# A change to a kernel

A Trainium2 kernel in Tile. Each change is traced through the code before it is run; then its result is given, and at the end why.

## The inputs

From the reference program:

~~~python
D_MODEL = 1024
BATCH = 1
SEQ = 256
DEPTH = 2
RET_HEADS = 4
RET_HEAD_DIM = 64
RET_WIDTH = RET_HEADS * RET_HEAD_DIM
RET_CHUNK = 128
SSM_GROUP_CH = 16
SSM_GROUPS = 16
SSM_WIDTH = SSM_GROUPS * SSM_GROUP_CH
SSM_STATE = 64
MLA_HEADS = 4
MLA_NOPE = 128
MLA_ROPE = 64
MLA_V = 128
MLA_QK = MLA_NOPE + MLA_ROPE
MLA_WIDTH = MLA_HEADS * MLA_V
MLA_Q_RANK = 256
MLA_KV_RANK = 128
ATTN_BLOCK = 128
D_MIX = RET_WIDTH + SSM_WIDTH + MLA_WIDTH
ROPE_DIM = 64
ROPE_BASE = 10000.0
D_FF = 3584
N_EXPERTS = 8
TOP_K = 2
MOE_BLOCK = 128
N_DENSE = (DEPTH + 1) // 2
N_MOE = DEPTH // 2
EPS = 1e-6
NEG_INF = -1e30
IN_SPLITS = (RET_WIDTH, RET_WIDTH, RET_WIDTH, RET_WIDTH, SSM_WIDTH, MLA_Q_RANK, MLA_KV_RANK, MLA_ROPE)
IN_COLS = sum(IN_SPLITS)
kernel_name = 'hybrid_retnet_s5_mla_moe_block'
~~~

The reference program's inputs, by name, type and shape:

~~~text
x: float32 [1, 256, 1024]
c: float32 [1, 1024]
positions: int32 [1, 256]
ada_w: float32 [2, 1024, 6144]
ada_b: float32 [2, 6144]
norm_pre_mix: float32 [2, 1024]
norm_post_mix: float32 [2, 1024]
norm_pre_ffn: float32 [2, 1024]
norm_post_ffn: float32 [2, 1024]
w_in: float32 [2, 1024, 1728]
ret_norm: float32 [2, 256]
ssm_a_re: float32 [2, 16, 64]
ssm_a_im: float32 [2, 16, 64]
ssm_b_re: float32 [2, 16, 64, 16]
ssm_b_im: float32 [2, 16, 64, 16]
ssm_c_re: float32 [2, 16, 16, 64]
ssm_c_im: float32 [2, 16, 16, 64]
ssm_d: float32 [2, 16, 16]
ssm_log_dt: float32 [2, 16]
ssm_glu_w: float32 [2, 256, 256]
ssm_glu_b: float32 [2, 256]
ssm_norm: float32 [2, 256]
mla_q_norm: float32 [2, 256]
mla_w_uq: float32 [2, 256, 768]
mla_kv_norm: float32 [2, 128]
mla_w_ukv: float32 [2, 128, 1024]
mla_norm: float32 [2, 512]
w_out: float32 [2, 1024, 1024]
ffn_w_gate: float32 [1, 1024, 3584]
ffn_w_up: float32 [1, 1024, 3584]
ffn_w_down: float32 [1, 3584, 1024]
moe_router: float32 [1, 1024, 8]
moe_w_gate: float32 [1, 8, 1024, 3584]
moe_w_up: float32 [1, 8, 1024, 3584]
moe_w_down: float32 [1, 8, 3584, 1024]
~~~

## The kernel

This version passes the check below. Parts that the changes do not touch are left out, as marked.

~~~python
import math
from contextlib import ExitStack
import numpy as np
import concourse.bass as bass
import concourse.tile as tile
from concourse import mybir
import concourse._compat as _compat
def _quiet(msg, *args, **kwargs):
    pass
_compat.warn_once_per_call_stack = _quiet
_compat.log.warn_once_per_call_stack = _quiet
F32 = mybir.dt.float32
F32R = mybir.dt.float32r
I32 = mybir.dt.int32
U32 = mybir.dt.uint32
AF = mybir.ActivationFunctionType
OP = mybir.AluOpType
AX = mybir.AxisListType
L = 2
D = 1024
DFF = 3584
NE = 8
EPS = 1e-6
IN_COLS = 1728
TWO_PI = 2.0 * math.pi
# ... lines 26 to 28 left out
def _parts_of_two_pi():
    out, rest = [], TWO_PI
    for _ in range(3):
        e = math.floor(math.log2(rest))
        q = 2.0 ** (e - 8)
        c = math.floor(rest / q) * q
        out.append(c)
        rest -= c
    out.append(float(np.float32(rest)))
# ... lines 38 to 61 left out
PC_PRE_MIX, PC_PRE_FFN, PC_RET, PC_SSM, PC_QN, PC_KVN, PC_MLN, PC_GLB, PC_SSD, PC_ARE, PC_AIM, PC_LDT, PC_C, PC_N = (
# ... lines 63 to 65 left out
def lay_out(i):
    o = {'positions': i['positions'], 'k_const': shape_constants()}
    cols = lambda v: v.reshape(-1, 128).T
    pc = np.zeros((128, PC_N), np.float32)
    for off, v in ((PC_PRE_MIX, i['norm_pre_mix']), (PC_PRE_FFN, i['norm_pre_ffn']), (PC_RET, i['ret_norm']),
# ... lines 71 to 75 left out
        pc[:, off:off + v.shape[1]] = v
    o['k_par'] = pc
    s5 = np.zeros((L, 2, 64, 4, 8, 2, 16), np.float32)
    for j, v in enumerate((i['ssm_b_re'], i['ssm_b_im'])):
# ... lines 80 to 82 left out
    for j, v in enumerate((i['ssm_c_re'], i['ssm_c_im'])):
# ... lines 84 to 98 left out
    up = lambda v: v.reshape(-1, 2, 4, 128, 7, 512).transpose(0, 4, 1, 3, 2, 5).reshape(-1, 7, 2, 128, 2048)
    down = lambda v: v.reshape(-1, 7, 4, 128, 2, 512).transpose(0, 1, 4, 3, 2, 5).reshape(-1, 7, 2, 128, 2048)
    for a, b in (('f', 'ffn'), ('m', 'moe')):
        o[a + 'g'], o[a + 'u'], o[a + 'd'] = up(i[b + '_w_gate']), up(i[b + '_w_up']), down(i[b + '_w_down'])
# ... lines 103 to 122 left out
class Stream:
    def __init__(self, K, order=None):
        self.K, self.order, self.dry = K, order or [], order is None
        self.next, self.tiles, self.used = 0, {}, [0, 0, 0, 0]
    def pump(self):
        K = self.K
        while self.next < len(self.order):
            key, src, shapes, phase = self.order[self.next]
# ... lines 131 to 134 left out
            free = [n > u for n, u in zip((K.NS, K.NSY, K.NSX if phase == K.phase else 0), self.used)]
            if True in free:
                where = free.index(True)
                t = (K.stg, K.stgy, K.stgx)[where].tile([128, 2048], F32, name="st")
            elif K.once:
# ... lines 140 to 146 left out
            for k, n in shapes:
                views.append(t[:, o:o + k * n].rearrange("p (k n) -> p k n", n=n))
                o += k * n
            self.tiles[key] = (views, where)
            self.next += 1
    def get(self, key, src, *shapes):
        if self.dry:
            self.order.append((key, src, shapes, self.K.phase))
# ... lines 155 to 159 left out
        return key in self.tiles
    def done(self, key):
        if self.dry:
# ... lines 163 to 171 left out
class Kernel:
    NS = 5
    NSX = NSY = 0
    stgx = stgy = once = None
# ... lines 176 to 182 stand in the diff
        self.null = Null()
        self.tc = tc if order is not None else self.null
        nc = self.nc = self.tc.nc
        self.T, self.V, self.S, self.G = nc.tensor, nc.vector, nc.scalar, nc.gpsimd
        self.queue = []
# ... lines 188 to 193 stand in the diff
    def dump(self, name, ap):
        if name in self.dbg:
            self.nc.sync.dma_start(self.a['dbg_' + name], ap)
    def bank(self, tag):
        return self.psum.tile([128, 512], F32, name=tag, bufs={'a': 4, 'b': 3, 'd': 1}[tag])
# ... lines 199 to 202 left out
    def split_half(self, raw, j, E=None):
# ... lines 204 to 207 left out
        src = raw[:, j * k:(j + 1) * k]
        self.S.copy(hi, src)
        (E or self.V).tensor_sub(lo, src, hi.bitcast(F32))
        return hi, lo
# ... lines 212 to 222 stand in the diff
        self.parts.setdefault(key, []).append(self.split_half(self.stream.tiles[key][0][0], j, E))
        self.plive += 1
        self.pnext += 1
        if j:
            self.stream.done(key)
    def want(self, key, src, k, n):
        if self.stream.dry and key not in self.wanted:
            self.wanted.add(key)
            self.stream.get(key, src, (k, n))
            self.porder.append(key)
    def w_piece(self, key, src, k, n):
        if self.stream.dry:
            self.want(key, src, k, n)
            return self.null, self.null
        self.stream.pump()
        while len(self.parts.get(key, ())) < 2:
            self.emit_split()
        return tuple(Halves(v) for v in zip(*self.parts[key]))
    def w_done(self, key, ahead=9):
        if self.stream.dry:
            return
        self.plive -= len(self.parts.pop(key))
        if ahead:
            self.ahead(ahead)
    def w_half(self, key, ahead=9):
        if self.stream.dry:
# ... lines 249 to 251 left out
        if ahead:
            self.ahead(ahead)
    def rpow(self, out, src, scale, n):
        self.V.tensor_scalar(out, src, scale, EPS, op0=OP.mult, op1=OP.add)
        self.G.tensor_tensor(out, out, self.mhalf[:, :n], op=OP.pow)
    def rsq2(self, ss):
        self.V.scalar_tensor_tensor(ss[:, 0:1], ss[:, 0:1], EPS, ss[:, 1:2], op0=OP.add, op1=OP.add)
        self.G.tensor_tensor(ss[:, 0:1], ss[:, 0:1], self.mhalf[:, :1], op=OP.pow)
    def wkt(self, shape, name, dt=F32, bufs=None):
        b = 4
        for n in shape[1:]:
            b *= n
        if b > 8192:
            raise ValueError(name)
        for lim, tag in ((4096, "h8"), (2048, "f4"), (1024, "f2"), (512, "f1")):
            if b > lim:
                t = self.wk.tile([128, 2 * lim // 4], dt, name=name, tag=tag, bufs=self.SLOTS[tag])
                return self.shaped(t, shape)
        return self.wk.tile(shape, dt, name=name, bufs=bufs or 1)
    def shaped(self, t, shape):
# ... lines 272 to 277 left out
        elif len(shape) == 4:
            v = v.rearrange("p (a b c) -> p a b c", a=shape[1], b=shape[2])
        elif len(shape) == 5:
            v = v.rearrange("p (a b c d) -> p a b c d", a=shape[1], b=shape[2], c=shape[3])
        return v
    def setup(self):
# ... lines 284 to 286 left out
        pc = self.pc = cst.tile([128, PC_N], F32, name="pc")
        nc.sync.dma_start(pc, a['k_par'])
        nc.sync.dma_start(kc[:, :C_MID], a['k_const'][:, :C_MID])
        pos = self.pos = self.adp.tile([128, 2], I32, name="pos")
# ... lines 291 to 293 left out
        self.rs = [cst.tile([128, 2], F32, name=f"rs{t}") for t in range(2)]
# ... lines 295 to 304 left out
        self.S.activation(cs, pc[:, PC_C:PC_C + 8], AF.Silu)
        self.c32 = self.adp.tile([128, 8, 32], F32, name="c32")
        self.V.tensor_copy(self.c32, cs[:, :, None].to_broadcast([128, 8, 32]))
        self.ldt = pc[:, PC_LDT:PC_LDT + 16]
# ... lines 309 to 313 left out
    def rope_tables(self):
# ... lines 315 to 318 left out
        for t in range(2):
            self.V.tensor_scalar(ang[:, t], kc[:, C_INV:C_INV + 32], posf[:, t:t + 1], None, op0=OP.mult)
# ... lines 321 to 328 left out
        self.V.tensor_scalar(self.sin2[:, :, 0], sn, -1.0, None, op0=OP.mult)
        self.V.tensor_copy(self.sin2[:, :, 1], sn)
    def sincos(self, x, n, sn, cs):
        V = self.V
        k = self.wkt([128, 64], "sck")[:, :n]
        r = self.wkt([128, 64], "scr")[:, :n]
        V.tensor_scalar(k, x, 1.0 / TWO_PI, MAGIC, op0=OP.mult, op1=OP.add)
        V.tensor_scalar(k, k, MAGIC, None, op0=OP.subtract)
        V.scalar_tensor_tensor(r, k, -PI_PARTS[0], x, op0=OP.mult, op1=OP.add)
        for c in PI_PARTS[1:]:
            V.scalar_tensor_tensor(r, k, -c, r, op0=OP.mult, op1=OP.add)
# ... lines 340 to 342 left out
        V.scalar_tensor_tensor(k, r, -1.0, r, op0=OP.mult, op1=OP.max)
        V.tensor_scalar(k, k, -1.0, math.pi / 2, op0=OP.mult, op1=OP.add)
        self.S.activation(cs, k, AF.Sin)
    def pexp(self, out, x, tmp, n):
        self.G.tensor_tensor(out, self.ebase[:, :n], x, op=OP.pow)
        self.V.tensor_scalar(tmp, x, E_REST, 1.0, op0=OP.mult, op1=OP.add)
        self.V.tensor_mul(out, out, tmp)
    def load_layer(self, l, q):
        t = self.P[l] = self.s5p.tile([128, 4, 8, 32], F32, name="s5par")
        q.dma_start(t.rearrange("p a g h -> p (a g h)"), self.a['k_s5'][l])
    def load_bias(self, l, u):
        t = self.b4[l, u] = self.adp.tile([128, 512], F32, name="b4", bufs=2)
        self.nc.gpsimd.dma_start(t, self.a['ada_b'][l, u][:, None, :].to_broadcast([4, 32, 512]))
    def ada_steps(self, l, u):
        state = {}
        gs = slice(64 * (u - 1), 64 * u)
        def piece(k):
            def f():
                if k == 0:
                    state['p'] = self.bank("d")
                    if u == 0:
                        self.m4 = self.adp.tile([128, 512], F32, name="m4")
                        src = self.a['post_gain'][l]
                        self.nc.gpsimd.dma_start(self.m4, src[:, None, :].to_broadcast([4, 32, 512]))
                        if l == 0:
                            self.load_bias(0, 0)
                    if (l, u) != (L - 1, 2):
                        self.load_bias(*((l, u + 1) if u < 2 else (l + 1, 0)))
                key = ('ada', l, u, k)
                st, = self.stream.get(key, self.a['ada_w'][l, u, k], (1, 2048))
                for g in range(4):
                    self.T.matmul(state['p'][32 * g:32 * g + 32, :], self.c32[:, k, :],
                                  st[:, 0, g * 512:(g + 1) * 512], start=(k == 0), stop=(k == 7),
                                  skip_group_check=True)
                self.stream.done(key)
# ... lines 378 to 383 left out
        def fin():
# ... lines 385 to 390 left out
            def rowb(g0, name):
# ... lines 392 to 394 left out
                self.nc.gpsimd.dma_start(t, d.rearrange("a (o n) -> o (a n)", o=1).to_broadcast([128, 1024]))
                return t
            def put(key, g0, gain):
                t = self.cst.tile([128, 8], F32, name=key, bufs=2)
                tv, src = t.rearrange("p (g i) -> p g i", g=2), pcs[:, g0:g0 + 2]
                if gain is None:
                    self.V.tensor_copy(tv, src)
                else:
                    gn = self.pc[:, gain + 8 * l:gain + 8 * l + 8].rearrange("p (g i) -> p g i", g=2)
                    self.V.scalar_tensor_tensor(tv, src, 1.0, gn, op0=OP.add, op1=OP.mult)
# ... lines 405 to 408 left out
            elif u == 1:
# ... lines 410 to 417 left out
    def s5_prep(self, l, E, E2, E3):
        V, T, S, P = self.V, self.T, self.S, self.P[l]
        tl = lambda shape, name: self.s5p.tile(shape, F32, name=name)
        par = self.pc[:, PC_ARE:PC_ARE + 32].rearrange("p (c l g) -> p l c g", c=2, l=2)[:, l]
        n8 = lambda name, n=1: tl([128, n, 8], "s5" + name)
        bc = lambda v, n: v[:, None].to_broadcast([128, n] + list(v.shape[1:]))
        dt, pr, r, tmp = n8("dt"), n8("pr", 2), n8("r"), n8("tmp")
        self.pexp(dt[:, 0], self.ldt[:, 8 * l:8 * l + 8], tmp[:, 0], 8)
        V.tensor_mul(pr, par, dt.to_broadcast([128, 2, 8]))
        self.pexp(r[:, 0], pr[:, 0], tmp[:, 0], 8)
# ... lines 428 to 433 left out
        self.sincos(pr[:, 1], 8, pw(1)[:, 2, 1], pw(1)[:, 1, 1])
        V.tensor_mul(pw(1)[:, 1:3, 0], pw(1)[:, 1:3, 1], r.to_broadcast([128, 2, 8]))
        V.tensor_scalar(pw(1)[:, 0], pw(1)[:, 2], -1.0, None, op0=OP.mult)
        def cmul(o, x, y, q):
# ... lines 438 to 440 left out
            V.tensor_scalar(o[:, 0], o[:, 2], -1.0, None, op0=OP.mult)
# ... lines 442 to 450 left out
        V.tensor_scalar(xy[:, 2], pw(1)[:, 1, 0], -1.0, 1.0, op0=OP.mult, op1=OP.add)
# ... lines 452 to 459 left out
        V.tensor_scalar(F[:, 0], F[:, 2], -1.0, None, op0=OP.mult)
        yield
        bc2 = lambda v: v[:, :, :, None].to_broadcast([128, 2, 8, 32])
        rep2 = lambda v: bc(v, 2)
        sq = lambda: (tl([128, 2, 8, 32], "q1"), tl([128, 2, 8, 32], "q2"))
        bb = tl([128, 2, 8, 32], "bb")
        q1, q2 = sq()
        E.tensor_mul(q1, rep2(P[:, 0]), bc2(F[:, 1:3]))
        E.tensor_mul(q2, rep2(P[:, 1]), bc2(F[:, 0:2]))
        E.tensor_add(bb, q1, q2)
# ... lines 470 to 472 left out
        for c in range(2):
            for g4 in range(2):
# ... lines 475 to 477 left out
                for q, i, v in ((q1, 0, c), (q2, 1, 1 - c)):
                    E.tensor_mul(q, bb[:, i, None, gs].to_broadcast([128, 4, 4, 32]),
                                 LP[:, 1:5, v, gs][:, :, :, None].to_broadcast([128, 4, 4, 32]))
                (E.tensor_add if c else E.tensor_sub)(pre.rearrange("p g j h -> p j g h"), q1, q2)
# ... lines 482 to 488 left out
        for c in range(2):
            S.activation(CZ[:, c, 4], P[:, 2 + c], AF.Copy, scale=-1.0 if c else 1.0)
# ... lines 491 to 506 left out
        for g in range(8):
            h, gq = divmod(g, 4)
            for c in range(2):
                T.matmul(p[32 * gq:32 * gq + 32, h * 128:(h + 1) * 128], bb[:, c, g, :],
# ... lines 511 to 513 left out
        for h in range(2):
            V.scalar_tensor_tensor(TT[:, h, 3], self.kc[:, C_I32:C_I32 + 32],
                                   self.pc[:, PC_SSD + 2 * l + h:PC_SSD + 2 * l + h + 1], TT[:, h, 3],
# ... lines 517 to 559 left out
    def gain_x(self, p, k4, A, B):
        hf = self.wkt([128, 4, 128], "hf")
# ... lines 562 to 581 left out
    def enter(self, parts, A, B):
        self.end_post()
        hf = self.turn_h(0, A, B)
# ... lines 585 to 589 left out
    def end_post(self):
        if self.tail:
            self.drain(self.post(1, *self.tail))
# ... lines 593 to 597 left out
        self.T.matmul(out, xh, wh, start=start, stop=False, skip_group_check=True)
        self.T.matmul(out, xh, wl, start=False, stop=False, skip_group_check=True)
        self.T.matmul(out, xl, wh, start=False, stop=stop, skip_group_check=True)
    def rope(self, out, src, t, nh, tmp):
        V = self.V
# ... lines 603 to 608 left out
    def post(self, t, ys, gate, room=None):
        V, S = self.V, self.S
# ... lines 611 to 621 left out
        for h in range(2):
            xs = self.x[:, t, hs[h]]
# ... lines 624 to 632 left out
    def mixer(self, l, order, chains):
# ... lines 634 to 636 left out
        g = dict(P=self.ch_proj(l), S=self.ch_s5(l), M=self.ch_mla(l), R=self.ch_ret(l), O=self.ch_out(l),
                 B=self.ch_bg(), x=self.ch_ahead())
# ... lines 639 to 662 left out
        key = ('win', l, name)
        wh, wl = self.w_piece(key, self.a['win_' + name][l], k1 - k0, width)
# ... lines 665 to 670 left out
        V, S, T, G, wkt, m = self.V, self.S, self.T, self.G, self.wkt, self.m
# ... lines 672 to 677 left out
        wh, wl = self.w_piece(('win', l, 'u'), self.a['win_u'][l], 8, 256)
# ... lines 679 to 735 left out
    def ch_s5(self, l):
        V, S, T, wkt, m = self.V, self.S, self.T, self.wkt, self.m
# ... lines 738 to 770 left out
        st = wkt([128, 2, 8, 64], "st5")
# ... lines 772 to 782 left out
        for h in range(2):
# ... lines 784 to 786 left out
            for lag in range(4):
                for gq in range(4):
                    rs = slice(32 * gq, 32 * gq + 32)
# ... lines 790 to 793 left out
        for h in range(2):
            pv = ps[h][:, :256].rearrange("p (n j) -> p n j", j=4)
            for i in range(4):
                for c in range(2):
                    for gq in range(4):
                        rs = slice(32 * gq, 32 * gq + 32)
# ... lines 800 to 853 left out
    def ch_mla(self, l):
        V, S, T, wkt, m, kc = self.V, self.S, self.T, self.wkt, self.m, self.kc
# ... lines 856 to 930 left out
        for t in range(2):
# ... lines 932 to 934 left out
            for b in range(2):
                p = self.bank("b")
                rs = slice(64 * b, 64 * b + 64)
# ... lines 938 to 989 left out
    def ch_ret(self, l):
        V, S, T, wkt, m, kc = self.V, self.S, self.T, self.wkt, self.m, self.kc
# ... lines 992 to 1005 left out
        for b in range(2):
            p0, p1 = self.bank("a"), self.bank("a")
            rs = slice(64 * b, 64 * b + 64)
            for h2 in range(2):
                T.matmul(p0[:, h2 * 256:(h2 + 1) * 256], qkT[rs, 2 + h2, 0:128], qkT[rs, h2, :],
                         start=True, stop=True)
            for h2 in range(2):
                T.matmul(p1[:, h2 * 128:(h2 + 1) * 128], qkT[rs, 2 + h2, 128:256], qkT[rs, h2, 128:256],
# ... lines 1014 to 1019 left out
        while 'rg' not in m:
# ... lines 1021 to 1034 left out
        V.tensor_reduce(rss, rsq, axis=AX.X, op=OP.add)
        self.rpow(rss, rss, 1.0 / 64, 8)
        yield
        V.tensor_mul(rsq, po8, rss[:, :, None].to_broadcast([128, 8, 64]))
# ... lines 1039 to 1050 left out
    def ch_out(self, l):
        m = self.m
        while 'cat_r' not in m or 'cat_s' not in m:
# ... lines 1054 to 1069 left out
        while 'cat_m' not in m or (l, 'Gm') not in self.mod:
            yield
        w = [get(1, 0), get(1, 1)]
        for t in range(2):
# ... lines 1074 to 1077 left out
            else:
                self.drain(self.post(t, ps[t], self.mod[l, 'Gm']))
# ... lines 1080 to 1083 left out
    def ffn_args(self, name, c, i, e=0):
        src = self.a[name]
        if e:
            at = lambda places: src[bass.ds(places[e], 1), c, i].rearrange("o p w -> (o p) w")
        else:
            at = src[0, c, i]
        return (('ffn', name, e, c, i), at, 4, 512)
    def raw_piece(self, name, c, i, e):
        key, src, k, n = self.ffn_args(name, c, i, e)
        return key, self.stream.get(key, src, (k, n))[0]
# ... lines 1094 to 1096 left out
    def ffn_dense(self, l, side=None):
        V, S, T = self.V, self.S, self.T
# ... lines 1099 to 1101 left out
        next(enter)
        self.bg(4)
        next(enter)
        self.drain(enter)
        ys = []
        NC = self.NC
        hT = {}
        def adv(n):
            for _ in range(n):
                if side is not None:
                    next(side, None)
# ... lines 1113 to 1129 left out
        def down_part(c, i, w, t, f):
            th, tlo = hT[c]
            s = slice(t * 128, (t + 1) * 128)
            self.mm3(ys[t][i], th[:, f, s], tlo[:, f, s], w[0][:, f], w[1][:, f], c == 0 and f == 0,
                     c == NC - 1 and f == 3)
# ... lines 1135 to 1144 left out
        def down_last(c):
            ws = [self.ffn_piece('fd', c, i) for i in range(2)]
            for t in range(2):
                for i in range(2):
                    for f in range(4):
                        down_part(c, i, ws[i][1:], t, f)
                if t:
                    self.tail = ys[t], self.mod[l, 'Gf']
                else:
                    self.drain(self.post(t, ys[t], self.mod[l, 'Gf']))
                    self.norm(t)
            for i in range(2):
                self.w_done(ws[i][0])
        for c in range(NC):
# ... lines 1159 to 1177 left out
            else:
                if c == 1:
                    ys.extend([[self.bank("b"), self.bank("d")], [self.bank("b"), self.bank("b")]])
                down(c - 1)
                adv(2)
        down_last(NC - 1)
    def fold_router(self, l):
        A, B = self.mod[l, 'Af'], self.mod[l, 'Bf']
# ... lines 1186 to 1189 left out
        for o, m in ((self.rw, A), (t, B)):
            self.V.tensor_mul(o, self.router, m[:, :, None].to_broadcast([128, 8, 8]))
        self.V.tensor_reduce(s, t.rearrange("p k e -> p e k"), axis=AX.X, op=OP.add)
# ... lines 1193 to 1195 left out
    def route(self, A, B):
        V, S, T, G, kc, wkt = self.V, self.S, self.T, self.G, self.kc, self.wkt
# ... lines 1198 to 1203 left out
        def turned(t):
            hf = []
            for k4 in range(2):
# ... lines 1207 to 1210 left out
                hf.append(wkt([128, 4, 128], "hf"))
                v = p.rearrange("p (k t) -> p k t", k=4)
                if t and k4:
                    V.tensor_copy(hf[1], v)
                else:
                    S.copy(hf[k4], v)
            return hf
        def logits(t, hf):
            for kk in range(8):
                T.matmul(pl[:, t * 8:(t + 1) * 8], hf[kk // 4][:, kk % 4], self.rw[:, kk],
                         start=(kk == 0), stop=(kk == 7))
        def scaled(t):
            V.scalar_tensor_tensor(lg[:, t], pl[:, t * 8:(t + 1) * 8], self.rs[t][:, 0:1], self.rb,
                                   op0=OP.mult, op1=OP.add)
        def parts(t):
            r = self.rs[t][:, 0:1]
            S.activation(self.xnh[:, t], self.x[:, t], AF.Copy, scale=r)
            V.scalar_tensor_tensor(self.xnl[:, t], self.x[:, t], r, self.xnh[:, t].bitcast(F32),
                                   op0=OP.mult, op1=OP.subtract)
        hf = [turned(0)]
        parts(0)
        logits(0, hf[0])
        hf.append(turned(1))
        self.end_norm(False)
        self.ahead(1)
        parts(1)
        logits(1, hf[1])
# ... lines 1238 to 1251 left out
        oh = wkt([128, 2, 2, 8], "roh")
        M = wkt([128, 2, 8], "rM", F32R)
        b4 = [128, 2, 2, 8]
        V.tensor_tensor(oh, kc[:, None, None, C_E8:C_E8 + 8].to_broadcast(b4), ixf[:, :, :, None].to_broadcast(b4),
                        op=OP.is_equal)
        V.tensor_add(M, oh[:, :, 0], oh[:, :, 1])
# ... lines 1258 to 1262 left out
        E = wkt([128, 6, 8], "rE")
        pm, wt, cnt = E[:, 2:4], E[:, 4:6], E[:, 1]
        V.scalar_tensor_tensor(pm, M.bitcast(F32), -1000.0, p[:, :16].rearrange("p (t e) -> p t e", t=2),
                               op0=OP.mult, op1=OP.add)
        V.tensor_scalar(pm, pm, 1000.0, None, op0=OP.add)
        R = self.R = wkt([128, 7, 8], "rR")
        self.pm, self.wt, self.cnt = R[:, 2:4], R[:, 4:6], R[:, 1]
        V.tensor_copy(self.pm[:, :, 0:1], pm[:, :, 0:1])
# ... lines 1271 to 1275 left out
        d = wkt([128, 2], "rd")
# ... lines 1277 to 1281 left out
        V.tensor_scalar(tmp, ex, 1.0, None, op0=OP.add)
        V.reciprocal(w[:, :, 0], tmp)
        V.tensor_mul(w[:, :, 1], ex, w[:, :, 0])
        V.tensor_mul(oh, oh, w[:, :, :, None].to_broadcast(b4))
        V.tensor_add(wt, oh[:, :, 0], oh[:, :, 1])
        yield
        e8 = kc[:, C_E8:C_E8 + 8]
        V.tensor_copy(E[:, 0], e8)
        key = wkt([128, 8], "rkey")
# ... lines 1291 to 1305 stand in the diff
        self.ri = wkt([128, 8], "rri", I32)
        V.tensor_copy(self.ri, R[:, 0])
    def know_places(self):
        if not self.stream.dry:
            sp = [mybir.EngineType.SP]
# ... lines 1311 to 1318 stand in the diff
                                 iota[:, None].to_broadcast([128, n, w]),
                                 at[:, t, :, None].to_broadcast([128, n, w]), op=OP.is_equal)
        return g
    def gather(self, g, w, A, B, X, ahead=0):
# ... lines 1323 to 1329 stand in the diff
                i = 0
                for part in (self.xnh, self.xnl):
                    for t in range(2):
                        T.matmul(ps[dd][:, :w], part[:, t, d * 128:(d + 1) * 128], g[:, t, :w],
                                 start=(i == 0), stop=(i == 3))
                        i += 1
            d = 2 * d2
            V.tensor_scalar(h[:, 0, :w], ps[0][:, :w], A[:, d:d + 1], B[:, d:d + 1], op0=OP.mult, op1=OP.add)
            d += 1
            S.activation(h[:, 1, :w], ps[1][:, :w], AF.Identity, bias=B[:, d:d + 1], scale=A[:, d:d + 1])
        def second(d2):
            h = hf.pop(d2)[:, :, :w]
            if len(X) == 2:
                hi, lo = (x[:, 2 * d2:2 * d2 + 2, :w] for x in X)
                S.copy(hi, h)
                V.tensor_sub(lo, h, hi.bitcast(F32))
# ... lines 1346 to 1355 stand in the diff
        gs = [g[:, t, j * 128:(j + 1) * 128].bitcast(F32) for t in range(2)]
        p = self.bank("a")
        for t in range(2):
            T.transpose(p[:, t * 128:(t + 1) * 128], gs[t], self.ident)
        T.matmul(p[:, 256:257], gs[0], w0, start=True, stop=False)
        T.matmul(p[:, 256:257], gs[1], w1, start=False, stop=True)
        gt = self.wkt([128, 256], "gt", F32R)
        ws = self.wkt([128, 1], "ws", bufs=3)
        S.copy(gt, p[:, :256])
        S.copy(ws, p[:, 256:257])
        return gt, ws
    def half_up(self, p, X, wh, wl, i, half):
        for k in range(4):
            xh, xl = (x[:, 4 * i + k] for x in X)
# ... lines 1370 to 1376 left out
                self.T.matmul(p[64 * t:64 * t + 64, :256], x[:, 4 * i + k], w[:, k, 256 * t:256 * t + 256],
                              start=(i == 0 and k == 0), stop=(i == 1 and k == 3), skip_group_check=True)
    def raw_turn(self, h):
# ... lines 1380 to 1386 stand in the diff
        for f in range(4):
            s = slice(64 * (f // 2), 64 * (f // 2) + 64)
            for i in range(2):
                self.T.matmul(y[64 * i:64 * i + 64, :], ht[:, f % 2, s], ws[i][:, f], start=(first and f == 0),
                              stop=(last and f == 3), skip_group_check=True)
# ... lines 1392 to 1401 left out
    def half_down(self, y, ht, wh, wl, first, last, half):
        for f in range(4):
            self.mm3(y, ht[0][:, f], ht[1][:, f], wh[:, f], wl[:, f], first and f == 0, last and f == 3)
            if f == 1:
                half()
    def y_parts(self, y, ws):
        yh = self.wkt([128, 512], "yh", F32R)
        yl = self.wkt([128, 512], "yl", F32R)
        self.S.activation(yh, y, AF.Copy, scale=ws[:, 0:1])
        self.V.scalar_tensor_tensor(yl, y, ws[:, 0:1], yh.bitcast(F32), op0=OP.mult, op1=OP.subtract)
        return yh, yl
    def scatter(self, yp, gt, h, first=False, rs=slice(0, 128)):
        def step(t):
            def f():
                p = self.bank("a")
                for i in range(2):
                    self.T.matmul(p, gt[rs, t * 128:(t + 1) * 128], yp[i][rs], start=(i == 0), stop=(i == 1))
                a = self.acc[:, t, h * 512:(h + 1) * 512]
                if first:
                    self.V.tensor_copy(a, p)
                else:
                    self.V.tensor_add(a, a, p)
            return f
        return [step(t) for t in range(2)]
    def moe(self, l):
        V, S, T = self.V, self.S, self.T
        A, B = self.mod[l, 'Af'], self.mod[l, 'Bf']
        route = self.route(A, B)
# ... lines 1430 to 1452 stand in the diff
                    key, w = self.raw_piece(name, c, i, r)
                    self.raw_up(p, xg[r], w, i)
                    self.stream.done(key)
                else:
                    key, wh, wl = self.ffn_piece(name, c, i, r)
# ... lines 1458 to 1503 stand in the diff
                todo.pop(0)()
            if prev is not None:
                pr, pc, ph = prev
                ht = (self.raw_turn if small(pr) else self.turn)(ph)
            if cur:
# ... lines 1509 to 1515 stand in the diff
                    pend.pop(0)()
            for f in todo:
# ... lines 1518 to 1539 stand in the diff
                prev = (r, c, h)
        while pend:
            pend.pop(0)()
        self.overflow(A, B, *over)
# ... lines 1544 to 1546 left out
            hs = [slice(h * 512, (h + 1) * 512) for h in range(2)]
            post = self.post(t, [self.acc[:, t, h] for h in hs], self.mod[l, 'Gf'], [r[:, t] for r in room])
            for h, _ in zip(hs, post):
                self.nc.sync.dma_start(o[:, t, h], self.x[:, t, h])
# ... lines 1551 to 1557 stand in the diff
        V.tensor_tensor_scan(cum, self.ones[:, 0:8], over, 0.0, op0=OP.mult, op1=OP.add)
        V.memset(lst, 0.0)
        for i in range(3):
            V.scalar_tensor_tensor(sel, cum, float(i + 1), over, op0=OP.is_equal, op1=OP.mult)
            V.tensor_mul(sel, sel, self.kc[:, C_E8:C_E8 + 8])
            V.tensor_reduce(lst[:, i:i + 1], sel, axis=AX.X, op=OP.add)
        V.tensor_copy(ni, cum[:, 7:8])
        return lst, ni
    def overflow(self, A, B, lst, ni):
        V, S, T, nc, wkt = self.V, self.S, self.T, self.nc, self.wkt
        NC = DFF // 512
        e8 = self.kc[:, C_E8:C_E8 + 8]
        if self.stream.dry:
# ... lines 1571 to 1591 stand in the diff
                raw = self.stg.tile([128, 2048], F32, name="st")
                nc.sync.dma_start(raw, self.a[name][bass.ds(e, 1), c, i].rearrange("o p w -> (o p) w"))
                raw = raw.rearrange("p (k n) -> p k n", n=n)
                return (Halves(v) for v in zip(*(self.split_half(raw, j) for j in range(2))))
            y = [self.bank("b"), self.bank("b")]
            none = lambda: None
            for c in range(NC):
                ps = []
                for w in ('mg', 'mu'):
                    p = self.bank("a")
                    for i in range(2):
                        wh, wl = piece(w, c, i, 4, 512)
                        self.half_up(p, X, wh, wl, i, none)
                    ps.append(p)
# ... lines 1606 to 1608 left out
                ht = self.turn(h)
                for i in range(2):
                    wh, wl = piece('md', c, i, 4, 512)
                    self.half_down(y[i], ht, wh, wl, c == 0, c == NC - 1, none)
            for i in range(2):
                for f in self.scatter(self.y_parts(y[i], ws), gt, i):
                    f()
            V.tensor_copy(oh[:, 0:3], lst[:, 1:4])
            V.tensor_copy(lst[:, 0:3], oh[:, 0:3])
    def drain(self, gen):
        for _ in gen:
            pass
    def pools(self, ctx, wk_slots, nsx=0):
        self.SLOTS = wk_slots
        tc = self.tc
        self.wk = ctx.enter_context(tc.tile_pool(name="wk", bufs=1, reuse_waits="tile"))
        self.NSX = nsx
        if nsx:
            self.stgx = ctx.enter_context(tc.tile_pool(name="stgx", bufs=nsx, reuse_waits="tile"))
    def run(self, upto=9):
        tc = self.tc
        with ExitStack() as ctx:
            pool = lambda **k: ctx.enter_context(tc.tile_pool(**k))
            self.cst = pool(name="cst", bufs=1)
            self.stg = pool(name="stg", bufs=self.NS)
            self.spl = pool(name="spl", bufs=self.NH)
            self.dram = pool(name="dram", bufs=2, space=bass.MemoryType.DRAM)
            self.psum = pool(name="psum", bufs=4, space=bass.MemoryType.PSUM)
            ctx.enter_context(tc.manual_schedule())
            self.P, self.mod, self.s5, self.b4 = {}, {}, {}, {}
            self.tail = None
            self.c_all, self.c_s5 = ctx, ctx.enter_context(ExitStack())
            self.s5p = self.c_s5.enter_context(tc.tile_pool(name="s5p", bufs=1, side="right"))
            with ExitStack() as c5:
                self.adp = c5.enter_context(tc.tile_pool(name="adp", bufs=1))
                if upto == 33:
                    with ExitStack() as c1:
                        self.pools(c1, dict(h8=2, f4=6, f2=6, f1=3))
# ... lines 1647 to 1651 left out
                        self.drain(self.ch_start())
                        self.drain(self.s5_prep(1, self.V, self.G, self.V))
# ... lines 1654 to 1659 left out
                with ExitStack() as c1:
                    self.pools(c1, dict(h8=2, f4=6, f2=6, f1=3))
                    self.queue += self.ada_steps(1, 2)
                    self.keep = 0
                    self.mixer(1, ORDER1, {})
                    self.end_post()
                if upto == 3:
# ... lines 1667 to 1673 stand in the diff
            self.pools(c1, dict(h8=2, f4=6, f2=6, f1=3))
            self.setup()
            self.queue = self.ada_steps(0, 0) + self.ada_steps(0, 1) + self.ada_steps(0, 2) \
                + self.ada_steps(1, 0)
            self.keep = 6
            self.mixer(0, ORDER0, dict(Z=self.s5_prep(0, self.V, self.G, self.V), N=self.ch_start()))
        if upto == 1:
            return
        if upto in (12, 34):
            self.NC = 2
        self.phase += 1
        with ExitStack() as c1:
            self.pools(c1, dict(h8=2, f4=4, f2=8, f1=1))
            self.load_layer(1, self.nc.gpsimd)
            side = self.s5_prep(1, self.G, self.G, self.G)
            self.queue += self.ada_steps(1, 1)
            self.ffn_dense(0, side)
            self.drain(side)
        if upto in (2, 12):
            return
def build(tc, a, dbg=None, upto=9):
    dry = Kernel(tc, a, dbg)
    dry.run(upto)
    K = Kernel(tc, a, dbg, (dry.stream.order, dry.porder))
# ... lines 1698 to 1712 left out
~~~

## The check

Each version is built for the chip and then run in the instruction-level simulator with its race detector on. The run must end, and the outputs must be finite and agree with the reference within bounds. A version can fail by a data race, a semaphore race, a deadlock, NaN or inf, wrong values, a read of memory that it has not written, or a refusal by the build. The simulator fills memory that was never written with NaN and refuses most reads of bytes that still belong to an earlier tile. Tile gives a tile its slot at its first write; tiles of one tag take their slots in the order in which the code first writes them, while other ready work may be reordered; a deadlock over slots is found when the kernel is built.

## Change 1, to the kernel above

~~~diff
--- before.py
+++ after.py
@@ -176,7 +176,7 @@
     NH = 5
     NC = DFF // 512
     KINDS = 'bbbbbsss'
-    TURNS = (0, 5, 1, 2, 6, 3, 4, 7)
+    LEAD = 3
     places = None
     def __init__(self, tc, a, dbg=None, order=None):
         self.a, self.dbg = a, dbg or {}
@@ -188,6 +188,7 @@
         self.phase = 0
         self.parts, self.pnext, self.plive = {}, 0, 0
         self.porder, self.wanted = [], set()
+        self.limit = None
         if order is not None:
             order, self.porder = order
         self.stream = Stream(self, order)
@@ -212,11 +213,14 @@
     def ahead(self, n=1, E=None):
         if self.stream.dry:
             return
-        while n and self.pnext < 2 * len(self.porder):
+        while n and self.pnext < (2 * len(self.porder) if self.limit is None else self.limit):
             if self.plive >= self.NH or not self.stream.loaded(self.porder[self.pnext // 2]):
                 return
             self.emit_split(E)
             n -= 1
+    def allow(self, key):
+        if not self.stream.dry:
+            self.limit = 2 * self.porder.index(key) + 2
     def emit_split(self, E=None):
         i, j = divmod(self.pnext, 2)
         key = self.porder[i]
@@ -1291,15 +1295,15 @@
         V.scalar_tensor_tensor(key, cnt, 8.0, e8, op0=OP.mult, op1=OP.subtract)
         V.memset(key[:, 0:1], 1e5)
         b8 = [128, 8, 8]
-        P = wkt([128, 8, 8], "rP")
+        RR = wkt([128, 7, 8, 8], "rRR")
+        P = RR[:, 6]
         place = wkt([128, 8], "rplace")
         V.tensor_tensor(P, key[:, None, :].to_broadcast(b8), key[:, :, None].to_broadcast(b8), op=OP.is_gt)
         V.tensor_reduce(place, P, axis=AX.X, op=OP.add)
         V.tensor_tensor(P, place[:, None, :].to_broadcast(b8), e8[:, :, None].to_broadcast(b8), op=OP.is_equal)
-        RR = wkt([128, 6, 8, 8], "rRR")
         b6 = [128, 6, 8, 8]
-        V.tensor_tensor(RR, E[:, :, None, :].to_broadcast(b6), P[:, None].to_broadcast(b6), op=OP.mult)
-        V.tensor_reduce(R[:, 0:6], RR, axis=AX.X, op=OP.add)
+        V.tensor_tensor(RR[:, 0:6], E[:, :, None, :].to_broadcast(b6), P[:, None].to_broadcast(b6), op=OP.mult)
+        V.tensor_reduce(R[:, 0:6], RR[:, 0:6], axis=AX.X, op=OP.add)
         for i in range(8):
             if i in (0, 5):
                 V.memset(R[:, 6, i:(5 if i == 0 else 8)], 128.0 if i == 0 else 64.0)
@@ -1311,8 +1315,13 @@
             self.places = [0] + [self.nc.values_load(self.ri[0:1, i:i + 1], engines=sp, min_val=0, max_val=NE - 1)
                                  for i in range(1, NE)]
             self.stream.pump()
-    def onehots(self, at, n, w):
-        g = self.wkt([128, 2, 256], "gm", F32R)
+    def onehots(self, at, n, w, gather=True):
+        if n * w > 128:
+            g = self.wkt([128, 2, 256], "gmw", F32R)
+        elif gather:
+            g = self.wk.tile([128, 2, 128], F32R, name="gm")
+        else:
+            g = self.wkt([128, 2, 128], "gms", F32R)
         iota = self.kc[:, C_IOTA:C_IOTA + w]
         for t in range(2):
             self.V.tensor_tensor(g[:, t, :n * w].rearrange("p (j s) -> p j s", j=n),
@@ -1323,7 +1332,7 @@
         V, S, T = self.V, self.S, self.T
         hf = {}
         def first(d2):
-            h = hf[d2] = X[0][:, 2 * d2:2 * d2 + 2] if len(X) == 1 else self.wkt([128, 2, 256], "hf")
+            h = hf[d2] = X[0][:, 2 * d2:2 * d2 + 2] if len(X) == 1 else self.wk.tile([128, 2, 128], F32, name="ghf")
             ps = [self.bank("a"), self.bank("a")]
             for dd in range(2):
                 d = 2 * d2 + dd
@@ -1346,10 +1355,10 @@
         for d2 in range(5):
             if d2 < ahead:
                 self.ahead(1)
+            if d2:
+                second(d2 - 1)
             if d2 < 4:
                 first(d2)
-            if d2:
-                second(d2 - 1)
             yield
     def slot_side(self, g, j, w0, w1):
         T, S = self.T, self.S
@@ -1380,7 +1389,7 @@
         p = self.bank("a")
         for j in range(2):
             self.T.transpose(p[:, j * 128:(j + 1) * 128], h[:, j * 128:(j + 1) * 128], self.ident)
-        ht = self.wkt([128, 2, 128], "hts", bufs=2)
+        ht = self.wkt([128, 2, 128], "hts")
         self.S.copy(ht, p[:, :256].rearrange("p (j n) -> p j n", j=2))
         return ht
     def raw_down(self, y, ht, ws, first, last):
@@ -1430,23 +1439,34 @@
         next(route)
         NC = self.NC
         small = lambda r: self.KINDS[r] == 's'
-        order = self.TURNS
-        xg, gts, ys, over = {}, {}, {}, []
+        bigs, smalls = ([r for r in range(NE) if small(r) == k] for k in (False, True))
+        lines = [[(r, c) for r in rs for c in range(NC)] for rs in (bigs, smalls)]
+        turns = lines[0][:self.LEAD]
+        rest = lines[0][self.LEAD:]
+        for i, t in enumerate(lines[1]):
+            turns.extend(rest[len(rest) * i // len(lines[1]):len(rest) * (i + 1) // len(lines[1])])
+            turns.append(t)
+        last = len(turns) - 1
+        xg, gts, ys, over, gens = {}, {}, {}, [], {}
         xs = self.wk.tile([128, 8, 192], F32, name="xs")
-        def big_x(r, n, ahead=0):
-            X = [self.wkt([128, 8, 256], name, F32R) for name in ("xgh", "xgl")]
-            for j in range(n):
-                xg[r + j] = [x[:, :, j * 128:(j + 1) * 128] for x in X]
-            return self.gather(self.onehots(self.pm[:, :, r:r + n], n, 128), n * 128, A, B, X, ahead)
+        def big_x(r, ahead=0):
+            xg[r] = X = [self.wkt([128, 8, 128], name, F32R) for name in ("xgh", "xgl")]
+            return self.gather(self.onehots(self.pm[:, :, r:r + 1], 1, 128), 128, A, B, X, ahead)
         def small_x():
-            for j in range(3):
-                xg[5 + j] = xs[:, :, j * 64:(j + 1) * 64]
+            for j, r in enumerate(smalls):
+                xg[r] = xs[:, :, j * 64:(j + 1) * 64]
             return self.gather(self.onehots(self.pm[:, :, 5:8], 3, 64), 192, A, B, [xs])
         def side(r):
             n, w = (2, 64) if small(r) else (1, 128)
-            g = self.onehots(self.pm[:, :, r:r + 1].to_broadcast([128, 2, n]), n, w)
+            g = self.onehots(self.pm[:, :, r:r + 1].to_broadcast([128, 2, n]), n, w, False)
             gts[r] = self.slot_side(g, 0, self.wt[:, 0, r:r + 1], self.wt[:, 1, r:r + 1])
-        def up(name, r, c, ahead=9):
+        def advance(name, make):
+            def f():
+                if name not in gens:
+                    gens[name] = make()
+                next(gens[name], None)
+            return f
+        def up(name, r, c):
             p = self.bank("a")
             for i in range(2):
                 if small(r):
@@ -1458,46 +1478,47 @@
                     self.half_up(p, xg[r], wh, wl, i, lambda: self.w_half(key))
                     self.w_done(key)
             return p
-        self.drain(big_x(0, 1, 2))
-        self.ahead(9)
-        gens = {}
-        def advance(name, make):
-            def f():
-                if name not in gens:
-                    gens[name] = make()
-                next(gens[name], None)
-            return f
         work = {(0, 0): [lambda: self.drain(route)],
-                (0, 1): [lambda: over.extend(self.overflow_list()), self.know_places],
-                (0, 3): [advance('s', small_x)] * 3, (0, 4): [advance('s', small_x)] * 3}
-        for r in order:
-            work.setdefault((r, 5 if r != order[0] else 6), []).append(lambda r=r: side(r))
-        for r, b in ((5, 1), (6, 3)):
-            for c in (2, 3):
-                work[r, c] = [advance(b, lambda b=b: big_x(b, 2))] * 3
-        turns = [(r, c) for r in order for c in range(NC)]
-        prev, pend, last = None, [], len(turns) - 1
-        banks = {}
-        free = 'bb' + 'b' + 'dbbb' + 'b' + 'dbbb' + 'b'
-        i = 0
-        for r in order:
-            n = 1 if small(r) else 2
-            banks[r], i = free[i:i + n], i + n
-        def scattered(r):
+                (0, 1): [lambda: over.extend(self.overflow_list()), self.know_places, lambda: self.drain(small_x())]}
+        for r in range(NE):
+            work.setdefault((r, 6), []).append(lambda r=r: side(r))
+            if r and not small(r):
+                for c in (3, 4, 5):
+                    work.setdefault((r - 1, c), []).extend([advance(r, lambda r=r: big_x(r))] * 2)
+        def key_of(name, i):
+            r, c = turns[i]
+            return None if small(r) else ('ffn', name, r, c, 1)
+        def allow(*keys):
+            keys = [k for k in keys if k]
+            if keys:
+                self.allow(keys[-1])
+        def finished(r, i, y):
             gt, ws = gts[r]
+            yp = self.y_parts(y, ws)
             if small(r):
-                yp = self.y_parts(ys[r][0], ws)
                 for h in range(2):
                     pend.extend(self.scatter(yp, gt, h, False, slice(64 * h, 64 * h + 64)))
+            else:
+                pend.extend(self.scatter(yp, gt, i, r == 0))
+        allow(key_of('mu', 0))
+        self.drain(big_x(0, 2))
+        self.ahead(9)
+        prev, pend = None, []
         for n in range(len(turns) + 1):
             cur = turns[n] if n <= last else None
             todo = list(work.get(cur, ()))
             if cur:
                 r, c = cur
                 w = 256 if small(r) else 512
+                if not small(r):
+                    allow(n and key_of('md', n - 1), key_of('mu', n), n and key_of('md', n - 1),
+                          n < last and key_of('mu', n + 1))
                 pg = up('mg', r, c)
                 sg = self.wkt([128, 512], "sg")[:, :w]
                 S.activation(sg, pg[:, :w], AF.Silu)
+                if small(r):
+                    allow(n and key_of('md', n - 1))
+                    self.ahead(2)
             if pend:
                 pend.pop(0)()
             elif todo:
@@ -1509,7 +1530,8 @@
                 pu = up('mu', r, c)
                 h = self.wkt([128, 512], "h")[:, :w]
                 V.tensor_mul(h, sg, pu[:, :w])
-                if small(r) and c == NC - 1 and n < last:
+                if small(r):
+                    allow(n and key_of('md', n - 1), n < last and key_of('mu', n + 1))
                     self.ahead(4)
             for _ in range(2):
                 if pend:
@@ -1518,22 +1540,22 @@
                 f()
             if prev is not None:
                 if pc == 0:
-                    ys[pr] = [self.bank(t) for t in banks[pr]]
+                    ys[pr] = [self.bank("d")] if small(pr) else [self.bank("b"), self.bank("b")]
                 if small(pr):
                     ps = [self.raw_piece('md', pc, i, pr) for i in range(2)]
                     self.raw_down(ys[pr][0], ht, [w for _, w in ps], pc == 0, pc == NC - 1)
                     for key, _ in ps:
                         self.stream.done(key)
+                    if pc == NC - 1:
+                        finished(pr, 0, ys[pr][0])
                 else:
                     for i in range(2):
                         key, wh, wl = self.ffn_piece('md', pc, i, pr)
                         self.half_down(ys[pr][i], ht, wh, wl, pc == 0, pc == NC - 1, lambda: self.w_half(key))
                         self.w_done(key)
                         if pc == NC - 1:
-                            gt, ws = gts[pr]
-                            pend.extend(self.scatter(self.y_parts(ys[pr][i], ws), gt, i, pr == 0))
+                            finished(pr, i, ys[pr][i])
                 if pc == NC - 1:
-                    scattered(pr)
                     for d in (xg, gts, ys):
                         d.pop(pr)
             if cur:
@@ -1551,7 +1573,7 @@
         self.dump(f'xf{l}', self.x.rearrange("p t n -> p (t n)"))
     def overflow_list(self):
         V, wkt = self.V, self.wkt
-        over, cum, sel = wkt([128, 8], "over"), wkt([128, 8], "cum"), wkt([128, 8], "osel")
+        over, cum, sel = wkt([128, 8], "rplace"), wkt([128, 8], "cum"), wkt([128, 8], "rkey")
         lst = wkt([128, 4], "olst")
         ni = wkt([128, 1], "oni", I32)
         V.tensor_tensor(over, self.cnt, self.R[:, 6], op=OP.is_gt)
@@ -1571,21 +1593,21 @@
             return
         n = nc.values_load(ni[0:1, 0:1], min_val=0, max_val=3)
         with self.tc.For_i(0, n):
-            oh, o7 = wkt([128, 8], "ooh"), wkt([128, 7], "oo7")
-            o78 = wkt([128, 7, 8], "oo78")
+            oh, o7 = wkt([128, 8], "rplace"), wkt([128, 7], "oo7")
+            o78 = wkt([128, 7, 24], "oo78")[:, :, :8]
             V.tensor_scalar(oh, e8, lst[:, 0:1], None, op0=OP.is_equal)
             V.tensor_mul(o78, self.R, oh[:, None].to_broadcast([128, 7, 8]))
             V.tensor_reduce(o7, o78, axis=AX.X, op=OP.add)
-            ei = wkt([128, 1], "oei", I32)
+            ei = wkt([128, 1], "oni", I32)
             V.tensor_copy(ei, o7[:, 0:1])
             e = nc.values_load(ei[0:1, 0:1], engines=[mybir.EngineType.SP], min_val=0, max_val=NE - 1)
-            pe, we = wkt([128, 2], "ope"), o7[:, 4:6]
+            pe, we = wkt([128, 2], "rd"), o7[:, 4:6]
             V.tensor_scalar(pe, o7[:, 2:4], o7[:, 6:7], None, op0=OP.subtract)
             g = wkt([128, 2, 256], "gm", F32R)
             for t in range(2):
                 V.tensor_scalar(g[:, t, 0:128], self.kc[:, C_IOTA:C_IOTA + 128], pe[:, t:t + 1], None,
                                 op0=OP.is_equal)
-            X = [wkt([128, 8, 256], name, F32R)[:, :, :128] for name in ("xgh", "xgl")]
+            X = [wkt([128, 8, 128], name, F32R) for name in ("xgh", "xgl")]
             self.drain(self.gather(g, 128, A, B, X))
             gt, ws = self.slot_side(g, 0, we[:, 0:1], we[:, 1:2])
             def piece(name, c, i, k, n):
@@ -1667,7 +1689,7 @@
                     return
             self.phase += 1
             with ExitStack() as c1:
-                self.pools(c1, dict(h8=5, f4=0, f2=6, f1=3), 2)
+                self.pools(c1, dict(h8=3, f4=4, f2=6, f1=3), 2)
                 self.moe(1)
     def first_layer(self, upto):
         with ExitStack() as c1:
~~~

### Trace

1. Hunks in order.
 - `TURNS` becomes `LEAD = 3`.
 - `limit` and `allow` cap `ahead`.
 - `P` becomes `RR[:, 6]` of a [128,7,8,8] tile.
 - `onehots` gains three kinds of tile: "gmw", an own "gm", and "gms".
 - `gather` takes an own "ghf", and `second` now stands before `first`.
 - "hts" loses `bufs=2`.
 - `moe` interleaves a big line (experts 0-4, banks b,b) with a small line (5-7, bank d). `big_x` handles one expert, and `finished` fills `pend`.
 - Names are merged: "rplace", "rkey", "oni", "rd". "oo78" is widened to 672 bytes.
 - Pools go from h8=5, f4=0 to h8=3, f4=4. f2=6 and f1=3 stay.

2. Does `RR` alias wrongly? 7·64·4 = 1792 bytes, so tag f2, as 1536 was. `P` is plane 6, and the product writes planes 0-5. `place` is reduced from `P` before `P` is rewritten. The last reduction reads `RR[:, 0:6]`. Nothing overlaps.

3. Does `gather` with "ghf" at one slot block? `first(0)` fills it. At d2=1 `second(0)` pops and reads it, then `first(1)` writes the next tile. At d2=4 only `second(3)` runs. Every old read precedes the new write in the code. Width is 128 for `big_x` and overflow; `small_x` has `len(X) == 1` and writes `xs`. The generator has 5 yields, and the work gives 3·2 = 6 calls, so it finishes at (r-1,5).

4. f4: each of `xgh`, `xgl` is 8·128·4 = 4096 bytes, tag f4. Expert r holds 2 until (r,6); expert r+1 takes 2 at (r,3). Expert r+2 starts at (r+1,3), after r's last read. Peak is 4 of 4. In bytes h8+f4 is 3·8192 + 4·4096 = 40960 = 5·8192. "gm" and "ghf" add 2048; "rP", "over", "osel", "ooh", "oo78", "oei", "ope" leave, about 640 padded. Growth is about 1.4 KiB; the total cannot be formed.

5. Merged names. "rplace" and "rkey" are reused after `self.drain(route)` at (0,0), while `overflow_list` runs at (0,1). In the loop `ei` takes "oni" after `n` was loaded from `ni`. `oh` takes "rplace", and nothing later in the loop body does. `pe` takes "rd", finished in the route. `over` is fully written by `tensor_tensor` before it is read. These close.

6. Does `allow` starve a piece? `w_piece` calls `emit_split` directly, which ignores `limit`; only `ahead` stops. The keys `('ffn', name, r, c, 1)` match `ffn_args`. The dry pass returns before `index`.

7. Turn positions. Small i has 3 + 32(i+1)//21 bigs before it. i=0 has 4 bigs, position 4. i=6, turn (5,6), has 13 bigs, position 19. Big 13, turn (1,6), has 7 smalls before it, position 20. Big 14, (2,0), is 21, and small 7, (6,0), is 22. At the end (4,6) is 54 and (7,6) is 55. So experts 5 and 1 finish in neighbouring turns.

8. f1=3 there. n=19: `side(5)` leaves `gt5`. n=20: `pend` is empty, so `todo.pop(0)()` runs `side(1)` before `raw_turn`: `gt5`, "gms", `gt1` = 3. Then "gms" is dead, and "hts" makes 3. n=55: `gt4`, "gms", `gt7` = 3; n=56: `gt4`, `gt7`, "hts" = 3. It fits exactly.

9. PSUM: bigs take two of three b banks, and `y_parts` reads both before the next expert's (r+1,0) down. Smalls take d one after another. `raw_down` writes partitions 0-63 and 64-127. The Trainium skill's PSUM page puts the clearing of written bits at bank × 32-partition quadrants, so the halves do not disturb one another.

10. f2=6: "sg", "h", `yh` and `yl` are each 512·4 = 2048 bytes. Can two finishing experts exceed six? `turn` is left out, so its outputs are first counted as zero.
 - End of n=20: `finished(5, 0, ...)` writes yh5, yl5 and queues four closures (two halves × two t), all reading that pair. Live: h20, yh5, yl5 = 3.
 - n=21: "sg" makes 4; `if pend: pend.pop(0)()` runs one closure; the turn consumes h20, leaving 3; h21 makes 4; the product ends "sg", leaving 3. The `range(2)` loop pops two more. Three of four are done; the closure for h=1, t=1 still reads yh5, yl5.
 - The down of (1,6) then runs in the same n=21. `finished(1, 0, ...)` adds two: 5. `finished(1, 1, ...)` adds two more: 7. h21 is read only by n=22's turn, the first y pair of expert 1 by its queued closures, and yh5/yl5 by the closure left in `pend`, popped at n=22.
 The seventh tile, the second `yl` of expert 1, has no slot in code order.

11. Did the old order have the same excess? There expert 1 went straight to 2: at the end of the down, h + four y = 5, then "sg" = 6, then one scatter, then the turn frees h and the new h makes 6. The peak is six with the turn's outputs outside f2. Its small experts left one closure before a neighbour that finished seven turns later, so two finishes never met.

12. Could reordering save it? The remaining scatter needs an "a" bank, and the up bank of n=22 comes first in that tag; neither needs the missing tile. A free scheduler could hoist both. The kernel enters `tc.manual_schedule()`, whose name points to code order, and then the scatter stands behind the `yl` write that waits for its release. The hidden `turn` leaves a doubt: were its two halves in f2, the old kernel would itself need seven in code order at step 11's place and would rely on reordering.

13. Remaining places. `first` is `r == 0`: expert 0 finishes at n=9, expert 5 at n=20, so `tensor_copy` fills `acc` before any add. At n=55, h plus four y is 5, and n=56 has no "sg"; three pops free the first pair before `finished(7)` adds two.

14. Weighing: widths, aliases, f4, f1 and PSUM close. The only count that breaks is f2 at n=21, seven live tiles in six slots, where the release stands later in the code than the wait. The forecast is a slot deadlock found at the build. The doubts are the scheduler's freedom and the hidden `turn`.

Verdict before the run: it deadlocks (chance of passing: 39 in 100).

### Result

The version passed the check. It also gave the right result on a Trainium2 chip.

## Why change 1 passed

A near version deadlocked:

~~~text
DeadlockException: Deadlock detected!
Tile tl_10574 (needed by I-10576, InstTensorTensor from kernel.py::1404) is waiting for a slot of tag 'f2' of pool 'wk' (bufs=6); all of that tag's slots are held by gm_10452, hf_10500, sg_10552, th_10573, yh_10527, yl_10528.
Tile wh_10628 (needed by I-10630, InstTensorCopy from kernel.py::210) is waiting for a slot of tag 'wh' (without tag= or offset=, a tile's tag is its name) of pool 'spl' (bufs=5); all of that tag's slots are held by wh_10554, wh_10558, wh_10600, wh_10604, wh_10610.
[cut]
~~~

From that version to this one (the hunks that bear on the fault; 5 others are left out):

~~~diff
--- before.py
+++ after.py
@@ -1316,6 +1316,11 @@
                                  for i in range(1, NE)]
             self.stream.pump()
-    def onehots(self, at, n, w):
-        g = self.wkt([128, 2, 256], "gm", F32R)
+    def onehots(self, at, n, w, gather=True):
+        if n * w > 128:
+            g = self.wkt([128, 2, 256], "gmw", F32R)
+        elif gather:
+            g = self.wk.tile([128, 2, 128], F32R, name="gm")
+        else:
+            g = self.wkt([128, 2, 128], "gms", F32R)
         iota = self.kc[:, C_IOTA:C_IOTA + w]
         for t in range(2):
@@ -1328,5 +1333,5 @@
         hf = {}
         def first(d2):
-            h = hf[d2] = X[0][:, 2 * d2:2 * d2 + 2] if len(X) == 1 else self.wkt([128, 2, 256], "hf")
+            h = hf[d2] = X[0][:, 2 * d2:2 * d2 + 2] if len(X) == 1 else self.wk.tile([128, 2, 128], F32, name="ghf")
             ps = [self.bank("a"), self.bank("a")]
             for dd in range(2):
@@ -1351,8 +1356,8 @@
             if d2 < ahead:
                 self.ahead(1)
+            if d2:
+                second(d2 - 1)
             if d2 < 4:
                 first(d2)
-            if d2:
-                second(d2 - 1)
             yield
     def slot_side(self, g, j, w0, w1):
@@ -1475,8 +1480,7 @@
             return p
         work = {(0, 0): [lambda: self.drain(route)],
-                (0, 1): [lambda: over.extend(self.overflow_list()), self.know_places] + [advance('s', small_x)] * 2,
-                (0, 2): [advance('s', small_x)] * 4}
+                (0, 1): [lambda: over.extend(self.overflow_list()), self.know_places, lambda: self.drain(small_x())]}
         for r in range(NE):
-            work.setdefault((r, 5), []).append(lambda r=r: side(r))
+            work.setdefault((r, 6), []).append(lambda r=r: side(r))
             if r and not small(r):
                 for c in (3, 4, 5):
~~~

The tightest place is tag f2 of pool `wk`, six slots of 2048 bytes. A gather is spread over trips, so its one-hot tile and its last `hf` live across the up, turn and down work between its steps.

In the near version both were f2 tiles. The message lists gm, hf, sg, th, yh, yl as holders while tl waits. By hand count this fits trip 39: expert 6 finished in trip 38 and left one y pair, and (3,3) in trip 38 started expert 4's gather. The message names no trip, so this is likely only. It also shows wh waiting with all five `spl` slots held; likely the down needs tl, and the work that would free gm, hf and sg stands behind that down or behind the write of tl on its engine.

This version writes `self.wk.tile([128, 2, 128], F32R, name="gm")` and the same form for "ghf", each under its own tag. Trip 39 then needs yh, yl, sg, th, tl and the new h39: six. The message lists no h, so h38 is taken to be free once the turn's transposes have read it. `second(d2 - 1)` before `first(d2)` lets the single "ghf" slot turn over. The wide "gmw" stays in f2, but `self.drain(small_x())` ends it within (0,1). Where code order would ask for seven at n=21, PE may run on in its own order while VectorE waits: the matmuls of expert 5's fourth scatter need no f2 slot. The rule is the check's own statement of slot order, plus the message.

The trace in hindsight. Step 12 went wrong: it took `tc.manual_schedule()` for one code order over all engines, although it fixes the order only on each engine, and the scatter's matmul is on PE while the `yl` write waits on VectorE. Step 10's seven is an excess in code order, not a cycle: the closure left in `pend` needs an "a" bank and its own y pair, no f2 slot. The count itself is short: with the turn's pair in f2, the seventh tile is already the `yl` of `finished(1, 0, ...)`, and the second `half_down` then frees th and tl.

Step 11 is false. With th and tl in f2, the passing kernel at (2,1) holds h, four y tiles and sg; after one scatter th can take the slot of h, which the turn's transposes have read, but tl would be seventh, yet it passes. Its f2 fit there already rested on PE running on while the `tl` write waits on VectorE, which step 12 half saw and did not weigh.

Steps 3 and 4 treated "gm" and "ghf" as order and bytes only. No step counted the two f2 slots they had left at trip 39. The other closures stand.

To carry over. When interleaving puts more live tiles under one shared tag, count the tiles held across trips, and call an excess a deadlock only if the release itself depends on the waiting tile, directly or through other waits (another slot, a tag's first-write order, a barrier, a control-flow block), or stands, in an engine's fixed order, behind work that waits for it; being later in the code is not enough while other engines can run on.
